# Folded hi/lo matmuls for the later input-projection chunks of the mixing phase, with their Vector-engine evacuation and step count

A Trainium2 kernel in raw Bass, reviewed for correctness before it was run.

## The reference

~~~python
import jax
import jax.numpy as jnp
from jax import lax
import numpy as np
D_MODEL = 1024
BATCH = 1
SEQ = 512
DEPTH = 2
DEC_BATCH = 8
DEC_SEQ = 1
PAST_LEN = 2048
PAGE_SIZE = 128
N_BRANCH = 4
BRANCH_WIDTH = D_MODEL // 2
SC_CONV_W = 3
CF_CONV_W = 31
N_HEADS = 8
N_KV_HEADS = 2
HEAD_DIM = 64
GROUP = N_HEADS // N_KV_HEADS
WINDOW = 128
ATTN_BLOCK = 128
ROPE_THETA = 10000.0
GLA_HEADS = 4
GLA_DK = 64
GLA_DV = BRANCH_WIDTH // GLA_HEADS
GLA_GATE_RANK = 16
GLA_GATE_NORM = 16.0
GLA_CHUNK = 64
D_FF = -(-8 * D_MODEL // (3 * 256)) * 256
NEG_INF = -1e30
RMS_EPS = 1e-6
LN_EPS = 1e-5
IN_SPLITS = (BRANCH_WIDTH, BRANCH_WIDTH, BRANCH_WIDTH,
             BRANCH_WIDTH, BRANCH_WIDTH,
             N_HEADS * HEAD_DIM, N_KV_HEADS * HEAD_DIM, N_KV_HEADS * HEAD_DIM,
             GLA_HEADS * GLA_DK, GLA_HEADS * GLA_DK, GLA_HEADS * GLA_DV,
             GLA_HEADS * GLA_DV, GLA_GATE_RANK,
             N_BRANCH * D_MODEL)
IN_WIDTH = sum(IN_SPLITS)
IN_SPLIT_POINTS = tuple(int(s) for s in np.cumsum(IN_SPLITS)[:-1])
kernel_name = 'hybrid_gated_branch_decoder_step'
def rms_norm(x, g):
    xf = x.astype(jnp.float32)
    y = xf * lax.rsqrt(jnp.mean(xf * xf, axis=-1, keepdims=True) + RMS_EPS)
    return (y * g.astype(jnp.float32)).astype(x.dtype)
def layer_norm(x, g, b):
    xf = x.astype(jnp.float32)
    mu = jnp.mean(xf, axis=-1, keepdims=True)
    xc = xf - mu
    y = xc * lax.rsqrt(jnp.mean(xc * xc, axis=-1, keepdims=True) + LN_EPS)
    return (y * g.astype(jnp.float32) + b.astype(jnp.float32)).astype(x.dtype)
def rope(x, pos):
    half = HEAD_DIM // 2
    inv = ROPE_THETA ** (-jnp.arange(half, dtype=jnp.float32) / half)
    ang = pos.astype(jnp.float32)[:, None] * inv[None, :]
    cos = jnp.cos(ang)[None, :, None, :]
    sin = jnp.sin(ang)[None, :, None, :]
    xf = x.astype(jnp.float32)
    x1, x2 = xf[..., :half], xf[..., half:]
    return jnp.concatenate([x1 * cos - x2 * sin, x2 * cos + x1 * sin], axis=-1).astype(x.dtype)
def causal_dwconv(buf, u, w, b=None):
    width = w.shape[0]
    ucat = jnp.concatenate([buf.astype(u.dtype), u], axis=1)
    y = lax.conv_general_dilated(ucat, w[:, None, :].astype(u.dtype), window_strides=(1,), padding='VALID',
                                 dimension_numbers=('NWC', 'WIO', 'NWC'), feature_group_count=u.shape[-1])
    if b is not None:
        y = y + b
    return y, ucat[:, ucat.shape[1] - (width - 1):]
def sliding_window_attention(q, k, v, k_buf, v_buf, start, sinks):
    B, L = q.shape[0], q.shape[1]
    W = k_buf.shape[1]
    qb_size = min(ATTN_BLOCK, L)
    nb = -(-L // qb_size)
    Lp = nb * qb_size
    pad = ((0, 0), (0, Lp - L), (0, 0), (0, 0))
    new_k_buf = jnp.concatenate([k_buf, k], axis=1)[:, -WINDOW:]
    new_v_buf = jnp.concatenate([v_buf, v], axis=1)[:, -WINDOW:]
    k_all = jnp.concatenate([k_buf, jnp.pad(k, pad)], axis=1)
    v_all = jnp.concatenate([v_buf, jnp.pad(v, pad)], axis=1)
    idx = (jnp.arange(nb) * qb_size)[:, None] + jnp.arange(qb_size + W)[None, :]
    kb = k_all[:, idx]
    vb = v_all[:, idx]
    qb = jnp.pad(q, pad).reshape(B, nb, qb_size, N_KV_HEADS, GROUP, HEAD_DIM)
    s = jnp.einsum('bnqkgd,bnskd->bnkgqs', qb, kb, preferred_element_type=jnp.float32) * (HEAD_DIM ** -0.5)
    qpos = start + jnp.arange(Lp).reshape(nb, qb_size)
    kpos = start - W + idx
    delta = qpos[:, :, None] - kpos[:, None, :]
    valid = (delta >= 0) & (delta < WINDOW) & (kpos[:, None, :] >= 0)
    s = jnp.where(valid[None, :, None, None], s, NEG_INF)
    sink = sinks.astype(jnp.float32).reshape(1, 1, N_KV_HEADS, GROUP, 1)
    m = jnp.maximum(jnp.max(s, axis=-1), sink)
    p = jnp.exp(s - m[..., None])
    denom = jnp.sum(p, axis=-1) + jnp.exp(sink - m)
    p = (p / denom[..., None]).astype(v.dtype)
    o = jnp.einsum('bnkgqs,bnskd->bnqkgd', p, vb).reshape(B, Lp, N_HEADS * HEAD_DIM)[:, :L]
    return o, new_k_buf, new_v_buf
def gla_recurrence(q, k, v, log_a, S0):
    B, L = q.shape[0], q.shape[1]
    C = min(GLA_CHUNK, L)
    n = -(-L // C)
    Lp = n * C
    pad = ((0, 0), (0, Lp - L), (0, 0), (0, 0))
    f32 = jnp.float32
    qf = jnp.pad(q.astype(f32) * (GLA_DK ** -0.5), pad).reshape(B, n, C, GLA_HEADS, GLA_DK)
    kf = jnp.pad(k.astype(f32), pad).reshape(B, n, C, GLA_HEADS, GLA_DK)
    vf = jnp.pad(v.astype(f32), pad).reshape(B, n, C, GLA_HEADS, GLA_DV)
    la = jnp.pad(log_a.astype(f32), pad).reshape(B, n, C, GLA_HEADS, GLA_DK)
    bcum = jnp.cumsum(la, axis=2)
    b_last = bcum[:, :, -1:]
    qe = qf * jnp.exp(bcum)
    ke = kf * jnp.exp(-bcum)
    kd = kf * jnp.exp(b_last - bcum)
    causal = jnp.tril(jnp.ones((C, C), dtype=bool))
    A = jnp.where(causal, jnp.einsum('bnthd,bnshd->bnhts', qe, ke), 0.0)
    o_intra = jnp.einsum('bnhts,bnshv->bnthv', A, vf)
    decay = jnp.exp(b_last[:, :, 0])
    def step(S, inp):
        qe_c, kd_c, v_c, dec_c = inp
        o_c = jnp.einsum('bthd,bhdv->bthv', qe_c, S)
        S = dec_c[..., None] * S + jnp.einsum('bthd,bthv->bhdv', kd_c, v_c)
        return S, o_c
    xs = (jnp.moveaxis(qe, 1, 0), jnp.moveaxis(kd, 1, 0), jnp.moveaxis(vf, 1, 0), jnp.moveaxis(decay, 1, 0))
    S, o_inter = lax.scan(step, S0.astype(f32), xs)
    o = o_intra + jnp.moveaxis(o_inter, 0, 1)
    return o.reshape(B, Lp, GLA_HEADS, GLA_DV)[:, :L], S
def trunk_layer(x, start, sc_buf, cf_buf, k_buf, v_buf, gla_state,
                norm_mix, w_in, conv_short, conv_conf, conv_conf_b, conf_ln_g, conf_ln_b,
                q_norm, k_norm, attn_sinks, w_gla_gate, b_gla_gate, gla_norm, w_branch, w_out,
                norm_ffn, w_ffn_in, w_ffn_out):
    B, L, _ = x.shape
    dt = x.dtype
    xn = rms_norm(x, norm_mix)
    proj = xn @ w_in
    (sc_h, sc_b, sc_c, cf_a, cf_b, aq, ak, av, gq, gk, gv, gg, ga, gates) = jnp.split(proj, IN_SPLIT_POINTS, axis=-1)
    conv_u, new_sc = causal_dwconv(sc_buf, sc_c * sc_h, conv_short)
    o_a = sc_b * conv_u
    c, new_cf = causal_dwconv(cf_buf, cf_a * jax.nn.sigmoid(cf_b), conv_conf, conv_conf_b)
    o_b = jax.nn.silu(layer_norm(c, conf_ln_g, conf_ln_b))
    pos = start + jnp.arange(L)
    q = rope(rms_norm(aq.reshape(B, L, N_HEADS, HEAD_DIM), q_norm), pos)
    k = rope(rms_norm(ak.reshape(B, L, N_KV_HEADS, HEAD_DIM), k_norm), pos)
    v = av.reshape(B, L, N_KV_HEADS, HEAD_DIM)
    o_c, new_k, new_v = sliding_window_attention(q, k, v, k_buf.astype(dt), v_buf.astype(dt), start, attn_sinks)
    log_a = jax.nn.log_sigmoid((ga @ w_gla_gate + b_gla_gate).astype(jnp.float32)) / GLA_GATE_NORM
    o_d, new_S = gla_recurrence(gq.reshape(B, L, GLA_HEADS, GLA_DK), gk.reshape(B, L, GLA_HEADS, GLA_DK),
                                gv.reshape(B, L, GLA_HEADS, GLA_DV), log_a.reshape(B, L, GLA_HEADS, GLA_DK), gla_state)
    o_d = (rms_norm(o_d.astype(dt), gla_norm) * jax.nn.silu(gg.reshape(B, L, GLA_HEADS, GLA_DV))).reshape(B, L, BRANCH_WIDTH)
    branches = jnp.stack([o_a, o_b, o_c, o_d], axis=2)
    branch_d = jnp.einsum('blrc,rcd->blrd', branches, w_branch)
    g = jax.nn.sigmoid(gates.reshape(B, L, N_BRANCH, D_MODEL))
    merged = jnp.einsum('blrd,blrd->bld', g, branch_d)
    x = x + merged @ w_out
    hu = rms_norm(x, norm_ffn) @ w_ffn_in
    h_gate, h_up = jnp.split(hu, 2, axis=-1)
    x = x + (jax.nn.silu(h_gate) * h_up) @ w_ffn_out
    return x, new_sc, new_cf, new_k, new_v, new_S.astype(dt)
def setup_inputs(seed: int = 0) -> dict:
    key = jax.random.key(seed)
    ks = jax.random.split(key, 25)
    f32 = jnp.float32
    def nrm(k, shape, scale):
        return scale * jax.random.normal(k, shape, f32)
    def gain(k, shape):
        return 1.0 + 0.02 * jax.random.normal(k, shape, f32)
    win_buf = min(WINDOW, PAST_LEN)
    return {
        'x_prompt': nrm(ks[0], (BATCH, SEQ, D_MODEL), 1.0),
        'x_sample': nrm(ks[1], (DEC_BATCH, DEC_SEQ, D_MODEL), 1.0),
        'cache_swa_k': nrm(ks[2], (DEPTH, DEC_BATCH, win_buf, N_KV_HEADS, HEAD_DIM), 1.0),
        'cache_swa_v': nrm(ks[3], (DEPTH, DEC_BATCH, win_buf, N_KV_HEADS, HEAD_DIM), 1.0),
        'state_sconv': nrm(ks[4], (DEPTH, DEC_BATCH, SC_CONV_W - 1, BRANCH_WIDTH), 1.0),
        'state_cconv': nrm(ks[5], (DEPTH, DEC_BATCH, CF_CONV_W - 1, BRANCH_WIDTH), 0.5),
        'state_gla': nrm(ks[6], (DEPTH, DEC_BATCH, GLA_HEADS, GLA_DK, GLA_DV), 1.0),
        'norm_mix': gain(ks[7], (DEPTH, D_MODEL)),
        'w_in': nrm(ks[8], (DEPTH, D_MODEL, IN_WIDTH), D_MODEL ** -0.5),
        'conv_short': nrm(ks[9], (DEPTH, SC_CONV_W, BRANCH_WIDTH), SC_CONV_W ** -0.5),
        'conv_conf': nrm(ks[10], (DEPTH, CF_CONV_W, BRANCH_WIDTH), CF_CONV_W ** -0.5),
        'conv_conf_b': nrm(ks[11], (DEPTH, BRANCH_WIDTH), 0.02),
        'conf_ln_g': gain(ks[12], (DEPTH, BRANCH_WIDTH)),
        'conf_ln_b': nrm(ks[13], (DEPTH, BRANCH_WIDTH), 0.02),
        'q_norm': gain(ks[14], (DEPTH, HEAD_DIM)),
        'k_norm': gain(ks[15], (DEPTH, HEAD_DIM)),
        'attn_sinks': nrm(ks[16], (DEPTH, N_HEADS), 0.5),
        'w_gla_gate': nrm(ks[17], (DEPTH, GLA_GATE_RANK, GLA_HEADS * GLA_DK), GLA_GATE_RANK ** -0.5),
        'b_gla_gate': nrm(ks[18], (DEPTH, GLA_HEADS * GLA_DK), 0.1),
        'gla_norm': gain(ks[19], (DEPTH, GLA_DV)),
        'w_branch': nrm(ks[20], (DEPTH, N_BRANCH, BRANCH_WIDTH, D_MODEL), BRANCH_WIDTH ** -0.5),
        'w_out': nrm(ks[21], (DEPTH, D_MODEL, D_MODEL), D_MODEL ** -0.5),
        'norm_ffn': gain(ks[22], (DEPTH, D_MODEL)),
        'w_ffn_in': nrm(ks[23], (DEPTH, D_MODEL, 2 * D_FF), D_MODEL ** -0.5),
        'w_ffn_out': nrm(ks[24], (DEPTH, D_FF, D_MODEL), D_FF ** -0.5),
    }
def reference(x_prompt, x_sample, cache_swa_k, cache_swa_v, state_sconv, state_cconv, state_gla,
              norm_mix, w_in, conv_short, conv_conf, conv_conf_b, conf_ln_g, conf_ln_b,
              q_norm, k_norm, attn_sinks, w_gla_gate, b_gla_gate, gla_norm, w_branch, w_out,
              norm_ffn, w_ffn_in, w_ffn_out):
    dt = x_prompt.dtype
    bp = x_prompt.shape[0]
    zero_sc = jnp.zeros((bp, SC_CONV_W - 1, BRANCH_WIDTH), dt)
    zero_cf = jnp.zeros((bp, CF_CONV_W - 1, BRANCH_WIDTH), dt)
    zero_kv = jnp.zeros((bp, WINDOW, N_KV_HEADS, HEAD_DIM), dt)
    zero_S = jnp.zeros((bp, GLA_HEADS, GLA_DK, GLA_DV), dt)
    yp, ys = x_prompt, x_sample
    sc_p, cf_p, k_p, v_p, S_p = [], [], [], [], []
    sc_s, cf_s, k_s, v_s, S_s = [], [], [], [], []
    for l in range(DEPTH):
        w = (norm_mix[l], w_in[l], conv_short[l], conv_conf[l], conv_conf_b[l], conf_ln_g[l], conf_ln_b[l],
             q_norm[l], k_norm[l], attn_sinks[l], w_gla_gate[l], b_gla_gate[l], gla_norm[l], w_branch[l], w_out[l],
             norm_ffn[l], w_ffn_in[l], w_ffn_out[l])
        yp, a1, a2, a3, a4, a5 = trunk_layer(yp, 0, zero_sc, zero_cf, zero_kv, zero_kv, zero_S, *w)
        sc_p.append(a1); cf_p.append(a2); k_p.append(a3); v_p.append(a4); S_p.append(a5)
        ys, b1, b2, b3, b4, b5 = trunk_layer(ys, PAST_LEN, state_sconv[l], state_cconv[l], cache_swa_k[l],
                                             cache_swa_v[l], state_gla[l], *w)
        sc_s.append(b1); cf_s.append(b2); k_s.append(b3); v_s.append(b4); S_s.append(b5)
    return (yp, ys,
            jnp.stack(sc_p), jnp.stack(sc_s),
            jnp.stack(cf_p), jnp.stack(cf_s),
            jnp.stack(k_p), jnp.stack(k_s),
            jnp.stack(v_p), jnp.stack(v_s),
            jnp.stack(S_p), jnp.stack(S_s))
_drawn_inputs = setup_inputs
def setup_inputs(seed=0):
    import zlib
    import numpy as np
    out = dict(_drawn_inputs(seed))
    spreads = {}
    factors = {'conv_conf_b': 3.066,
     'conf_ln_g': 5.463,
     'conf_ln_b': 6.088,
     'q_norm': 8.0,
     'k_norm': 2.798,
     'attn_sinks': 64.0,
     'gla_norm': 6.8,
     'norm_ffn': 2.971}
    for name, (base, spread) in spreads.items():
        noise = np.random.default_rng([zlib.crc32(name.encode()), seed]).standard_normal(out[name].shape)
        drawn = base * np.exp(spread * noise) if base else spread * noise
        out[name] = jnp.asarray(drawn.astype(out[name].dtype))
    for name, factor in factors.items():
        out[name] = (out[name] * factor).astype(out[name].dtype)
    return out
~~~

## The kernel before

This version passed the check below.

Parts that the change does not touch are left out, as marked.

~~~python
from contextlib import ExitStack
import numpy as np
import concourse.bass as bass
from concourse import mybir
F32 = mybir.dt.float32
F32R = mybir.dt.float32r
U32 = mybir.dt.uint32
ALU = mybir.AluOpType
ACT = mybir.ActivationFunctionType
AX = mybir.AxisListType.X
P = 128
D_MODEL = 1024
SEQ = 512
DEPTH = 2
NS = 8
T = SEQ + NS
TH = T // 2
TA = 256
BW = 512
KD = D_MODEL // P
KB = BW // P
HEAD = 64
GROUP = 4
NKV = 2
WIN = 128
CHUNK = 64
NCHUNK = SEQ // CHUNK
NBLK = SEQ // P
D_FF = 2816
FC = D_FF // P
FA = 12
FB = FC - FA
W1, W2 = 3, 31
RMS_EPS, LN_EPS = 1e-6, 1e-5
NEG = -1e30
C_SCH, C_SCB, C_SCC, C_CFA, C_CFB = 0, 512, 1024, 1536, 2048
C_AQ, C_AK, C_AV, C_GQ, C_GK, C_GV, C_GG, C_GA, C_GATE = 2560, 3072, 3200, 3328, 3584, 3840, 4352, 4864, 4880
SLOTS = []
def _add(kind, *chunks):
    for c in chunks:
        SLOTS.append((kind, c))
for _p in (0, 2):
    _add("cfb", _p, _p + 1)
# ... lines 44 to 47 left out
for _p in (0, 2):
    _add("sch", _p, _p + 1)
    _add("scc", _p, _p + 1)
    _add("scb", _p, _p + 1)
def _gate_steps(r):
    for half in range(2):
        _add(("gate", r), *range(4 * half, 4 * half + 4))
        _add(("branch", r), *range(4 * half, 4 * half + 4))
_gate_steps(0)
_add("gq", 0, 1)
_add("gk", 0, 1)
_add("gv", 0, 1, 2, 3)
_add("ga", 0)
_add("gg", 0, 1, 2, 3)
_gate_steps(2)
_gate_steps(1)
_gate_steps(3)
NSLOT = len(SLOTS)
FIRST = {}
for _n, _k in enumerate(SLOTS):
    FIRST.setdefault(_k[0], _n)
S_AQ, S_AV, S_SCH, S_GATE_A, S_GA, S_GATE_B = (FIRST[k] for k in ("aq", "av", "sch", ("gate", 0), "ga", ("gate", 1)))
TILE_OF = []
_t = 0
for _kind, _c in SLOTS:
    if isinstance(_kind, tuple) and _kind[0] == "branch":
        TILE_OF.append(([_t], (_c % 2) * KB * P))
        _t += _c % 2
    elif _kind == "ga":
        TILE_OF.append(([_t, _t + 1], 0))
        _t += 2
    else:
        TILE_OF.append(([_t], 0))
        _t += 1
TILES_MIX = _t
TILE_LEN = [1024] * TILES_MIX
for _t in TILE_OF[S_GA][0]:
    TILE_LEN[_t] = 512
LAST_USE = {t: n for n, (ts, _) in enumerate(TILE_OF) for t in ts}
TILE_LEN += [1024] * 2
def last_tile(n):
    return TILE_OF[min(n, NSLOT - 1)][0][-1] + (n + 2 >= NSLOT) + (n + 1 >= NSLOT)
UNITS_MIX = TILES_MIX // 2
UNITS_O = KD // 2
UNITS = UNITS_MIX + UNITS_O + FA + KD + FB + KD
VEC_STEPS, ACT_STEPS, POOL_STEPS = 315, 163, 4
N_O = NSLOT
N_F1A = N_O + KD
N_F2A = N_F1A + 2 * FA
N_F1B = N_F2A + KD
N_F2B = N_F1B + 2 * FB
CHUNKS = N_F2B + KD
T_O = TILES_MIX
T_F1A = T_O + KD
T_F2A = T_F1A + 2 * FA
T_F1B = T_F2A + 2 * KD
T_F2B = T_F1B + 2 * FB
ATT = [S_AV + n for n in (7, 9, 12, 14, 16, 19, 21, 23)]
ATP = [S_AV + n for n in (9, 11, 14, 16, 19, 21, 23, 25)]
A_STEPS = len(ATT)
SATT = S_AV + 4
G_VT, G_Z, G_KDT, G_U = S_GA + 1, S_GA + 3, S_GA + 9, S_GA + 13
LN_CONV, LN_SUM, LN_XC, LN_VAR, LN_Y = S_GA - 3, S_GA + 7, S_GA + 8, S_GA + 11, S_GA + 13
G_A = [S_GA + n for n in (15, 19, 21, 23)]
G_S = [S_GA + 26, S_GA + 28]
G_N = S_GA + 30
LO_FIRST = (*range(S_GA + 5, S_GA + 8), *range(G_N, G_N + 6))
TAPS = [(c, w) for w in range(W2) for c in (0, 1)] + [(c, w) for w in range(W2) for c in (2, 3)]
TAPS_AT = {}
_left = len(TAPS)
for _first, _last, _m in ((4, 5, 5), (6, 7, 4), (8, 9, 5), (10, 11, 4), (12, 15, 2), (16, 17, 1), (20, 20, 2),
                          (21, 21, 1), (22, 22, 3), (23, 23, 1), (26, 26, 1), (27, 27, 3), (29, 29, 2), (34, 34, 3),
                          (35, 35, 1), (36, 36, 2), (37, 37, 1), (39, 41, 1), (42, 49, 5), (50, 53, 4)):
    for _n in range(_first, _last + 1):
        TAPS_AT[_n] = min(_m, _left)
        _left -= TAPS_AT[_n]
assert _left == 0, _left
PAR = {}
_at = 0
for _name, _w in (("gffn", KD), ("cs", KB * W1), ("cc", KB * W2), ("ccb", KB), ("lng", KB), ("lnb", KB),
                  ("qn", 1), ("kn", 1), ("sink", NKV * GROUP), ("sink64", 1), ("bg", 2), ("gn", 1), ("wg", 2 * P)):
    PAR[_name] = (_at, _at + _w)
    _at += _w
NPAR = _at
CST = {}
_at = 0
for _name, _w in (("cos", T), ("sin", T), ("amask", 2 * P), ("ident", P), ("ones", P), ("ones64", P),
                  ("eye4", NS // 2)):
    CST[_name] = (_at, _at + _w)
    _at += _w
NCST = _at
def constants():
    c = np.zeros((P, NCST), np.float32)
    half = HEAD // 2
    inv = np.float32(10000.0) ** (-np.arange(half, dtype=np.float32) / np.float32(half))
    pos = np.concatenate([np.arange(SEQ), np.full(NS, 2048)]).astype(np.float32)
    ang = (pos[:, None] * inv[None, :]).astype(np.float32)
    ang = np.tile(ang.T, (4, 1))
    q = np.arange(P)
    def put(name, v):
        a, b = CST[name]
        c[:v.shape[0], a:b] = v
    put("cos", np.cos(ang))
# ... lines 151 to 162 left out
    glam = ((s // CHUNK == t // CHUNK) & (s <= t)).astype(np.uint32)
    tt = np.arange(T)
    scanm = np.tile(((tt % CHUNK != 0) & (tt < SEQ)).astype(np.float32), (P, 1))
    return c, glam, scanm
def build(nc, wt, xt, gm, par, cst, glam_d, scan_d, kc, vc, scst, ccst, gst,
          yt, o_sc, o_scs, o_cc, o_ccs, o_k, o_ks, o_v, o_vs, o_g, o_gs):
    ctx = ExitStack()
    with ctx:
# ... lines 171 to 177 left out
        SL = T * 4
        raw = place("raw", [P, 2, 2048])
        whi = place("whi", [P, 4, 1024], F32R)
        wlo = place("wlo", [P, 4, 1024], F32R)
        xs = place("xs", [P, 2, KD, T], F32R)
        xhi, xlo = xs[:, 0], xs[:, 1]
        rstd = place("rstd", [P, T])
        cs = place("cs", [P, NCST])
        glam = place("glam", [P, P], U32)
# ... lines 187 to 256 left out
        acc = ctx.enter_context(nc.psum_tensor("acc", [P, 2, 1024], F32))
        m4 = ctx.enter_context(nc.psum_tensor("m4", [P, 4, 512], F32))
        def acc_of(slot):
            return acc[:, slot, 512 - TA:512 - TA + T]
        def rest_of(slot):
            return acc[:, slot, 0:TA]
        def flat(t):
# ... lines 264 to 273 left out
        def sem(name):
            s = ctx.enter_context(nc.semaphore(name))
# ... lines 276 to 440 left out
        with nc.Block() as block:
# ... lines 442 to 485 left out
            def _(pe):
                for layer in range(DEPTH):
                    def product(out, a_hi, a_lo, b_hi, b_lo, first, last):
# ... lines 489 to 492 left out
                        return ins
                    def folded(slot, a_hi, a_lo, b, hp, first, last):
                        out, b_hi, b_lo = acc_of(slot), b[:, hp], b[:, 1 - hp]
                        def low():
# ... lines 497 to 507 left out
                        return nc.tensor.matmul(out[:, TA:T], a_lo, b_hi[:, TA:T], start=False, stop=last)
                    def slot_of(n):
                        return (n + layer * CHUNKS) % 2
                    def tile_ready(t):
# ... lines 512 to 519 left out
                    def side(n):
# ... lines 521 to 535 left out
                        if n == S_AV + 3:
                            pe.wait_ge(s["acc_out"], at("acc_out", layer) + S_AV + 1)
                            pe.wait_ge(s["qk_ln"], at("qk_ln", layer) + 5)
                            for b in range(NBLK):
# ... lines 540 to 649 left out
                        for b in range(NBLK):
                            if n == G_A[b] + 1:
# ... lines 652 to 660 left out
                                for p in range(2):
                                    for cc in range(2):
# ... lines 663 to 667 left out
                                        for hh in range(2):
                                            r = slice(hh * HEAD, hh * HEAD + HEAD)
                                            ins = nc.tensor.matmul(m4[:, 2 + hh, o:o + CHUNK], sh[r, ch - 1, p],
                                                                   gq[r, p, t0:t0 + CHUNK], start=False, stop=cc == 1,
                                                                   skip_group_check=True)
                                ins.then_inc(s["ga_o"], 1)
                        for b in range(NBLK):
                            if n == G_A[b]:
# ... lines 676 to 679 left out
                                for p in range(2):
                                    for hh in range(2):
                                        r = slice(hh * HEAD, hh * HEAD + HEAD)
                                        ins = nc.tensor.matmul(m4[:, hh, p * P:p * P + P], gk[r, p, b * P:b * P + P],
                                                               gq[r, p, b * P:b * P + P], start=True, stop=True)
                                ins.then_inc(s["ga_a"], 1)
                        for p in range(2):
# ... lines 687 to 700 left out
                            if n == G_S[p] + 1:
                                pe.wait_ge(s["gs_s"], at("gs_s", layer) + p + 1)
                                pe.wait_ge(s["gqz_done"], at("gqz_done", layer) + 1)
                                for b in range(NS):
                                    cols = slice(b % 4 * 32, b % 4 * 32 + 32)
                                    ins = nc.tensor.matmul(m4[cols, 2, 0:P], gqz[:, p, b], s0[p][:, b], start=b < 4,
                                                           stop=b >= 4)
# ... lines 708 to 710 left out
                                if p:
                                    pe.wait_ge(s["gs_g"], at("gs_g", layer) + 1)
                                nc.tensor.transpose(m4[:, 3, 0:P], o16, ident)\
                                    .then_inc(s["gs_t"], 1)
                        h = n - G_N
                        if 0 <= h < 4:
                            pe.wait_ge(s["gn_sq"], at("gn_sq", layer) + h + 1)
                            if h == 0:
                                pe.wait_ge(s["gs_s"], at("gs_s", layer) + 2)
                            if h == 1:
                                pe.wait_ge(s["gs_g"], at("gs_g", layer) + 2)
                            if h >= 2:
                                pe.wait_ge(s["gn_r"], at("gn_r", layer) + h - 1)
                            sum_over_channels(2 * (h % 2), [tmp[:, 2]], "gn_mm")
                    done = 0
                    order = {0: 0, 2: 1, 1: 2, 3: 3}
                    for n in range(2):
                        if layer:
                            pe.wait_ge(s["acc_out"], at("acc_out", layer) + n - 1)
                        tile_ready(n)
                    for k in range(KD):
                        if k == KD - 1:
                            side(0)
                        pe.wait_ge(s["xlo_done"], at("xlo_done", layer) - KD + k + 1)
                        for n in range(2):
                            w = slice(k * P, k * P + P)
                            ins = product(acc_of(slot_of(n)), whi[:, n, w], wlo[:, n, w], xhi[:, k], xlo[:, k],
                                          k == 0, k == KD - 1)
                            if k == KD - 1:
                                ins.then_inc(s["acc_done"], 1)
                    side(1)
                    for n, (kind, c) in enumerate(SLOTS):
                        if n < 2:
                            continue
                        pe.wait_ge(s["acc_out"], at("acc_out", layer) + n - 1)
                        tiles, off = TILE_OF[n]
                        tile_ready(tiles[-1])
                        if isinstance(kind, tuple) and kind[0] == "branch":
                            i, buf = order[kind[1]], kind[1] in (1, 2)
                            for k in range(KB):
                                if c == 0:
                                    pe.wait_ge(s["o_split"], at("o_split", layer) + 4 * i + k + 1)
                                w = slice(off + k * P, off + k * P + P)
                                ins = product(acc_of(slot_of(n)), whi[:, tiles[0] % 4, w], wlo[:, tiles[0] % 4, w],
                                              ohi[buf][:, k], olo[buf][:, k], k == 0, k == KB - 1)
                        else:
                            per = KD // len(tiles)
                            for k in range(KD):
                                t = tiles[k // per] % 4
                                w = slice((k % per) * P, (k % per) * P + P)
                                ins = product(acc_of(slot_of(n)), whi[:, t, w], wlo[:, t, w], xhi[:, k], xlo[:, k],
                                              k == 0, k == KD - 1)
                        ins.then_inc(s["acc_done"], 1)
                        side(n)
                    def whole(n, t, e, b, hp, ready=None, first=0, parity=0):
                        pe.wait_ge(s["acc_out"], at("acc_out", layer) + n - 1)
                        tile_ready(t)
                        ts = (e + first) % 4
                        for k in range(KD):
                            if ready is not None:
                                pe.wait_ge(s[ready], at(ready, layer) + k + 1)
                            w = slice(k * P, k * P + P)
                            ins = folded(slot_of(parity), whi[:, ts, w], wlo[:, ts, w], b(k), hp, k == 0, k == KD - 1)
                        ins.then_inc(s["acc_done"], 1)
                    def of_x(k):
                        return xs[:, :, k]
                    def of_m(k):
                        return ms[:, :, k * T:k * T + T]
                    for e in range(2):
                        pe.wait_ge(s["acc_out"], at("acc_out", layer) + N_O + e - 1)
                        tile_ready(T_O + e)
                    for ks in (range(KD - 1), range(KD - 1, KD)):
                        for e in range(2):
                            for k in ks:
                                pe.wait_ge(s["m_split"], at("m_split", layer) + k + 1)
                                w = slice(k * P, k * P + P)
                                ins = folded(slot_of(N_O + e), whi[:, (T_O + e) % 4, w], wlo[:, (T_O + e) % 4, w],
                                             of_m(k), 1, k == 0, k == KD - 1)
                            if ks[-1] == KD - 1:
                                ins.then_inc(s["acc_done"], 1)
                    for e in range(2, 4):
                        whole(N_O + e, T_O + e, e, of_m, 1, None, T_O, N_O + e)
                    with pe.Fori(1, KD // 4) as i:
                        for e in range(4):
                            whole(i * 4 + (N_O + e), i * 4 + (T_O + e), e, of_m, 1, None, T_O, N_O + e)
                    def ffn_in(n0, t0, count, first_half):
                        whole(n0, t0, 0, of_x, 0, "xlo_done" if first_half else None, t0, n0)
                        if first_half:
                            pe.wait_ge(s["ss_done"], at("ss_done", layer) + KD)
                            sum_over_channels(0, [ssum], "ss_mm")
                        for e in range(1, 4):
# ... lines 802 to 805 left out
                    def ffn_out(n0, t0, count, before):
                        half = count // 2
                        def chunk(n, t, e, ready):
                            pe.wait_ge(s["acc_out"], at("acc_out", layer) + n - 1)
                            tile_ready(t + 1)
                            for k in range(count):
                                if ready:
                                    pe.wait_ge(s["h_lo"], at("h_lo", layer) + before + k + 1)
                                ts = (2 * e + k // half + t0) % 4
                                w = slice((k % half) * P, (k % half) * P + P)
                                ins = folded(slot_of(n0 + e), whi[:, ts, w], wlo[:, ts, w], hs[:, :, k], 0,
                                             k == 0, k == count - 1)
                            ins.then_inc(s["acc_done"], 1)
# ... lines 819 to 828 left out
            def _(a):
# ... lines 830 to 832 left out
                for t in range(2):
                    nc.scalar.activation(whi[:, t], raw[:, 0, t * 1024:t * 1024 + 1024], ACT.Copy)\
                        .then_inc(s["hi_done"], 1)
                a.wait_ge(s["gm_in"], 16)
# ... lines 837 to 844 left out
                for layer in range(DEPTH):
# ... lines 846 to 1045 left out
                    for n, (kind, c) in enumerate(SLOTS):
# ... lines 1047 to 1054 left out
                        if kind == "cfb" or gate or kind == "gg":
                            a.wait_ge(s["acc_out"], at("acc_out", layer) + n + 1)
                            dst = tmp[:, c % 2] if kind == "gg" else gt[:, c % 4 if gate else c % 2]
                            sigmoid(dst, gg[:, c] if kind == "gg" else dst, "e_done")
                        if kind in ("aq", "ak"):
                            i = n - S_AQ
                            a.wait_ge(s["acc_out"], at("acc_out", layer) + n + 1)
                            if i:
                                a.wait_ge(s["qk_ss"], at("qk_ss", layer) + i)
# ... lines 1064 to 1076 left out
                    for i in range(UNITS_O):
                        ahead(i // 2, i % 2, N_O, 2, 1024, T_O // 2, T_O)
                        for j in range(2 * i, 2 * i + 2):
                            a.wait_ge(s["acc_out"], at("acc_out", layer) + N_O + j + 1)
                            act(xhi[:, j], x[:, j], name="xhi_done", scale=par_("gffn", j))
                    def ffn_in(n0, t0, count, before, next_len, first_half):
                        def unit(i, e, length):
                            if isinstance(i, int) and i == 0 and e == 0 and first_half:
                                ahead(i, e, n0, 2, length, t0 // 2, t0, length if length < 1024 else 1024)
                                a.wait_ge(s["ss_mm"], at("ss_mm", layer) + 2)
                                rsqrt(halves(rstd[:]), m_halves(0), 1.0 / D_MODEL, RMS_EPS, "rstd_ln", "rstd_done")
                            else:
                                ahead(i, e, n0, 2, length, t0 // 2, t0, length if length < 1024 else 1024)
                            j = i * 2 + (e + before + 1)
                            a.wait_ge(s["acc_out"], at("acc_out", layer) + i * 4 + (n0 + 2 * e + 1))
                            nc.scalar.activation(gt[:, 2 * e + 1], gt[:, 2 * e], ACT.Exp, scale=-1.0)\
                                .then_inc(s["h_x"], 1)
# ... lines 1094 to 1109 left out
                    def ffn_out(n0, t0, count, last):
                        length = count // 2 * P
                        if not last:
                            with a.Fori(0, KD // 2 - 1) as i:
                                for e in range(2):
# ... lines 1115 to 1119 left out
                        for j in range(KD):
                            off = length if j < KD - 1 else 1024
                            ahead(j // 2, j % 2, n0, 1, off, t0 // 2, t0, off)
                            a.wait_ge(s["acc_out"], at("acc_out", layer) + n0 + j + 1)
                            a.dma_start(yt[:, j], x[:, j]).then_inc(y_out, 16)
                            act(xhi[:, j], x[:, j], name="xhi_done", scale=gmix[:, j:j + 1])
# ... lines 1126 to 1133 left out
            def _(dve):
                nc.vector.memset(small[:], 0.0)
                for t in range(2):
                    dve.wait_ge(s["hi_done"], t + 1)
                    nc.vector.tensor_tensor(wlo[:, t], raw[:, 0, t * 1024:t * 1024 + 1024], whi[:, t].bitcast(F32),
                                            ALU.subtract).then_inc(s["lo_done"], 1)
                def square_in(k):
                    dve.wait_ge(s["ss_sq"], k + 1)
                    if k == 0:
                        nc.vector.tensor_copy(ssum[:], tmp[:, 0]).then_inc(s["ss_done"], 1)
                    else:
                        dve.wait_ge(s["ss_done"], k)
                        nc.vector.tensor_tensor(ssum[:], ssum[:], tmp[:, k % 3], ALU.add).then_inc(s["ss_done"], 1)
                dve.wait_ge(s["gm_in"], 16)
                for k in range(KD):
                    dve.wait_ge(s["xhi_done"], k + 1)
                    nc.vector.scalar_tensor_tensor(out=xlo[:, k], in0=x[:, k], scalar=gmix[:, k:k + 1],
                                                   in1=xhi[:, k].bitcast(F32), op0=ALU.mult, op1=ALU.subtract)\
                        .then_inc(s["xlo_done"], 1)
                    if k:
                        square_in(k - 1)
                square_in(KD - 1)
                for layer in range(DEPTH):
                    st = Steps(dve, "vec_order", layer)
                    def tt(out, in0, in1, op, name=None):
                        return st(nc.vector.tensor_tensor(out, in0, in1, op), name)
                    def stt(out, in0, scalar, in1, op0, op1, name=None):
                        return st(nc.vector.scalar_tensor_tensor(out=out, in0=in0, scalar=scalar, in1=in1, op0=op0,
                                                                 op1=op1), name)
                    def lo(e, ts, length, t, off=0):
                        dve.wait_ge(s["hi_done"], at("hi_done", layer) + t - 1)
                        nc.vector.tensor_tensor(wlo[:, ts, 0:length], raw[:, e, off:off + length],
                                                whi[:, ts, 0:length].bitcast(F32), ALU.subtract)\
                            .then_inc(s["lo_done"], 1)
                    def mix_lo(t):
                        lo((t // 2) % 2, t % 4, TILE_LEN[t], t, (t % 2) * 1024)
                    def x_lo(k, gain, count):
                        dve.wait_ge(s["xhi_done"], at("xhi_done", layer) + count)
                        stt(xlo[:, k], x[:, k], gain, xhi[:, k].bitcast(F32), ALU.mult, ALU.subtract,
                            "xlo_done")
                    def split(out, in_, hi_, name, ready):
                        dve.wait_ge(s[ready[0]], at(ready[0], layer) + ready[1])
                        tt(out, in_, hi_.bitcast(F32), ALU.subtract, name)
                    def slot_of(n):
                        return (n + layer * CHUNKS) % 2
                    def out_of(n, dst, name="acc_out"):
                        dve.wait_ge(s["acc_done"], at("acc_done", layer) + n + 1)
                        return tt(dst, acc_of(slot_of(n)), rstd[:], ALU.mult, "acc_out")
                    dve.wait_ge(cst_in, 48)
                    zero = [st(nc.vector.memset(cfu[:, :, 0:W2 - 1], 0.0))]
                    lo_next = [2]
                    tap = [0]
                    tap_points = {}
                    written = {}
                    exp_index, exp_at = {}, {}
                    for n, (kind, c) in enumerate(SLOTS):
                        if kind in ("cfb", "gg") or (isinstance(kind, tuple) and kind[0] == "gate"):
                            exp_index[n] = len(exp_index) + 1
                            exp_at[kind, c] = exp_index[n]
                    adds = [0]
                    def gla_tmp(p):
                        return (tmp[:, 2], ge[:]) if p == 0 else (tmp[:, 0], tmp[:, 1])
                    def side(n):
                        if n == 4:
                            dve.wait_ge(s["par_in"], at("par_in", layer) + 16)
                        if SLOTS[n - 1][0] == "scb":
                            c = SLOTS[n - 1][1]
                            split(olo[0][:, c], sct[:, c % 2], ohi[0][:, c], "o_split", ("o_hi", c + 1))
                        if SLOTS[n - 1][0] == "gg":
                            c = SLOTS[n - 1][1]
                            dve.wait_ge(s["e_done"], at("e_done", layer) + exp_index[n - 1])
                            tt(gg[:, c], gg[:, c], tmp[:, c % 2], ALU.mult, "gg_done")
                        c = n - (S_AQ + 4)
                        if 0 <= c < 5:
                            v = q[:, c] if c < GROUP else kt[:]
                            dve.wait_ge(s["qk_r"], at("qk_r", layer) + c + 1)
                            if c:
                                st.need(("qk_out", c))
                            r1 = tt(halves(gt[:, 2]), m_halves(2), halves(sinm), ALU.mult, "qk_rot")
                            r2 = tt(v, v, cosm, ALU.mult)
                            st.need(r1, r2)
                            tt(v, v, gt[:, 2], ALU.add, "qk_out")
                        c = n - (S_AQ + 2)
                        if 0 <= c < 5:
                            v = q[:, c] if c < GROUP else kt[:]
                            dve.wait_ge(s["qk_rn"], at("qk_rn", layer) + c + 1)
                            stt(v, v, par_("qn" if c < GROUP else "kn"), gt[:, 1], ALU.mult, ALU.mult, "qk_n")
                        if n == SATT:
                            st.need(("qk_out", 5))
                            dve.wait_ge(s["kts_in"], at("kts_in", layer) + 16)
                            dve.wait_ge(s["qz_zero"], at("qz_zero", layer) + 1)
                            st(nc.vector.tensor_copy(kts[:, :, WIN - 1], kt[:, SEQ:T]))
                            for kv in range(NKV):
                                r = slice(kv * HEAD, kv * HEAD + HEAD)
                                for j in range(2):
                                    o = j * NS + kv * GROUP
# ... lines 1230 to 1233 left out
                        if n == SATT + 1:
# ... lines 1235 to 1237 left out
                            st.need(st(nc.vector.reduce_max(smax, sprob[:], AX)))
                            st.need(tt(smax, smax, par_("sink64"), ALU.max))
                            st(nc.vector.tensor_scalar(snmax, smax, -1.0, None, ALU.mult), "s_sub")
                        if n == SATT + 2:
                            dve.wait_ge(s["s_exp"], at("s_exp", layer) + 1)
                            st.need(tt(slsum, slsum, sesink, ALU.add))
                            st.need(st(nc.vector.reciprocal(srl, slsum)))
                            st(nc.vector.tensor_scalar(sprob[:], sprob[:], srl, None, ALU.mult), "s_p")
# ... lines 1246 to 1250 left out
                        if n == SATT + 4:
                            dve.wait_ge(s["s_pv"], at("s_pv", layer) + 1)
                            for kv in range(NKV):
                                r = slice(kv * HEAD, kv * HEAD + HEAD)
                                o = m4[r, 3, 0:NS * NS].rearrange("p (b v g) -> p v g b", b=NS, v=NKV)
                                st(nc.vector.tensor_copy(q[r, :, SEQ:T], o[:, kv]), "s_out")
                        for g in range(NBLK * NKV):
                            blk = g // 2
                            sinks = par_("sink", 0, NKV * GROUP).rearrange("p (v h) -> p v h", v=NKV)\
                                [:, :, g % 2 * 2:g % 2 * 2 + 2]
                            w = slice(0 if blk else P, 2 * P)
                            width = w.stop - w.start
                            if n == ATT[g] + 1:
# ... lines 1264 to 1269 left out
                                for b in range(2):
                                    sc_ = m4[:, b].rearrange("p (h n) -> p h n", h=2)[:, :, w]
                                    r = stt(prob[:, 2 * b:2 * b + 2, w], sc_, HEAD ** -0.5, mask, ALU.mult, ALU.add)
                                st.need(r)
                                st.need(st(nc.vector.reduce_max(rmax, prob[:, :, w], AX)))
                                rmax2 = rmax.rearrange("p (v h) -> p v h", v=NKV)
                                st.need(tt(rmax2, rmax2, sinks, ALU.max))
                                tt(esink.rearrange("p (v h) -> p v h", v=NKV), sinks, rmax2, ALU.subtract)
                                st(nc.vector.tensor_scalar(nmax, rmax, -1.0, None, ALU.mult), "a_max")
# ... lines 1279 to 1521 left out
                    def folded_add(xj, slot, chunk):
                        nc.vector.tensor_tensor(xj, xj, acc_of(slot), ALU.add).then_inc(s["acc_fold"], 1)
                        dve.wait_ge(s["acc_fold"], at("acc_fold", layer) + chunk + (1 - N_O))
                        nc.vector.tensor_tensor(xj[:, 0:TA], xj[:, 0:TA], rest_of(slot), ALU.add)\
                            .then_inc(s["acc_out"], 1)
                    dve.wait_ge(s["x_in"], at("x_in", layer) + 16)
                    for j in range(KD):
                        ahead(j // 4, (j // 2) % 2, 1024, T_O, j % 2)
                        dve.wait_ge(s["acc_done"], at("acc_done", layer) + N_O + j + 1)
                        folded_add(x[:, j], slot_of(N_O + j), N_O + j)
                        dve.wait_ge(s["acc_out"], at("acc_out", layer) + N_O + j + 1)
                        x_lo(j, par_("gffn", j), j + 1)
                    def folded_scale(dst, slot, chunk, n0, before):
                        head, tail = dst[:, 0:TA], dst[:, TA:T]
                        nc.vector.tensor_copy(head, rest_of(slot)).then_inc(s["acc_rest"], 1)
                        nc.vector.tensor_tensor(tail, acc_of(slot)[:, TA:T], rstd[:, TA:T], ALU.mult)
                        dve.wait_ge(s["acc_rest"], at("acc_rest", layer) + chunk + (2 * before + 1))
                        nc.vector.tensor_tensor(head, acc_of(slot)[:, 0:TA], head, ALU.add).then_inc(s["acc_fold"], 1)
                        dve.wait_ge(s["acc_fold"], at("acc_fold", layer) + chunk + (n0 - N_O + 1))
                        nc.vector.tensor_tensor(head, head, rstd[:, 0:TA], ALU.mult).then_inc(s["acc_out"], 1)
                    def ffn_in(n0, t0, count, before, next_len, first_half):
                        def unit(i, e, length):
# ... lines 1544 to 1558 left out
                            folded_scale(r, slot_of(n0 + 2 * e + 1), i * 4 + (2 * e + 1), n0, before)
                            dve.wait_ge(s["acc_out"], at("acc_out", layer) + i * 4 + (n0 + 2 * e + 2))
                            nc.vector.tensor_tensor(t, t, r, ALU.mult).then_inc(s["h_h"], 1)
                            dve.wait_ge(s["h_hi"], at("h_hi", layer) + j)
# ... lines 1563 to 1599 left out
            def _(g):
                for layer in range(DEPTH):
# ... lines 1602 to 1613 left out
                    for n, (kind, c) in enumerate(SLOTS):
# ... lines 1615 to 1618 left out
                        if kind in (("branch", 2), ("branch", 1)):
                            g.wait_ge(s["acc_out"], at("acc_out", layer) + n + 1)
                            st(nc.gpsimd.tensor_tensor(mg[:, c], mg[:, c], gt[:, c % 4], ALU.add), "add_done")
                        if n == LN_Y + KB + 2:
                            g.wait_ge(s["ln_o"], at("ln_o", layer) + KB)
                            nc.gpsimd.memset(gqz[:], 0.0).then_inc(s["gqz_zero"], 1)
                    def square_add(g, xj, e, done):
                        nc.gpsimd.tensor_tensor(tmp[:, e], xj, xj, ALU.mult).then_inc(s["ss_sq"], 1)
                        g.wait_ge(s["ss_sq"], at("ss_sq", layer) + done + 1)
                        g.wait_ge(s["ss_done"], at("ss_done", layer) + done)
                        nc.gpsimd.tensor_tensor(ssum[:], ssum[:], tmp[:, e], ALU.add).then_inc(s["ss_done"], 1)
                    for j in range(KD):
                        g.wait_ge(s["acc_out"], at("acc_out", layer) + N_O + j + 1)
                        if j == 0:
                            nc.gpsimd.tensor_tensor(tmp[:, 0], x[:, 0], x[:, 0], ALU.mult).then_inc(s["ss_sq"], 1)
                            g.wait_ge(s["ss_sq"], at("ss_sq", layer) + 1)
                            nc.gpsimd.tensor_copy(ssum[:], tmp[:, 0]).then_inc(s["ss_done"], 1)
                        else:
                            square_add(g, x[:, j], j % 2, j)
                    g.wait_ge(s["acc_out"], at("acc_out", layer) + N_F2B + 1)
                    nc.gpsimd.tensor_tensor(tmp[:, 0], x[:, 0], x[:, 0], ALU.mult).then_inc(s["ss_sq"], 1)
                    g.wait_ge(s["ss_sq"], at("ss_sq", layer) + KD + 1)
                    nc.gpsimd.tensor_copy(ssum[:], tmp[:, 0]).then_inc(s["ss_done"], 1)
                    g.wait_ge(s["acc_out"], at("acc_out", layer) + N_F2B + 2)
                    square_add(g, x[:, 1], 1, KD + 1)
                    with g.Fori(1, KD // 2) as i:
                        for e in range(2):
                            g.wait_ge(s["acc_out"], at("acc_out", layer) + i * 2 + (N_F2B + e + 1))
                            square_add(g, column(x, i * 2 + e), e, i * 2 + (KD + e))
        nc.all_engine_barrier(sems_to_clear=range(first_sem.num, last_sem.num + 1))
# ... lines 1649 to 1652 left out
def lay_out(inputs):
# ... lines 1654 to 1706 left out
    put("qn", np.tile(f["q_norm"], (1, NKV))[:, :, None])
    put("kn", np.tile(f["k_norm"], (1, NKV))[:, :, None])
    put("sink", np.broadcast_to(f["attn_sinks"][:, None, :], (DEPTH, P, NKV * GROUP)))
    sinks = np.zeros((DEPTH, 4, 32, 1), np.float32)
    sinks[:, :, 0:2 * NS] = np.tile(f["attn_sinks"], (1, 2))[:, None, :, None]
# ... lines 1712 to 1729 left out
_OUTS = [("yt", (P, KD, T)), ("o_sc", (DEPTH, P, KB, W1 - 1)), ("o_scs", (DEPTH, P, W1 - 1, KB, NS)),
# ... lines 1731 to 1733 left out
def kernel(**inputs):
# ... lines 1735 to 1738 left out
    ins = [nc.dram_tensor("in_" + k, list(v.shape), mybir.dt.from_np(v.dtype), kind="ExternalInput").ap()
           for k, v in arrays.items()]
    outs = [nc.dram_tensor(k, list(shape), F32, kind="ExternalOutput").ap() for k, shape in _OUTS]
# ... lines 1742 to 1759 left out
~~~

## The change

The later chunks of the mixing projection should use the same `folded` matmul scheme that the output and FFN projections already use. In that scheme the first 256 token columns leave one partial product in `rest_of(slot)` and the other in `acc_of(slot)`. A list `FOLDED` selects every chunk from the GLA queries onward except `ga` and the branch products. `out_of` adds the two partial sums on the Vector engine before it scales by `rstd`, and `VEC_STEPS` grows to cover the extra ordered steps.

~~~diff
--- before.py
+++ after.py
@@ -89,9 +89,9 @@
     return TILE_OF[min(n, NSLOT - 1)][0][-1] + (n + 2 >= NSLOT) + (n + 1 >= NSLOT)
 UNITS_MIX = TILES_MIX // 2
 UNITS_O = KD // 2
 UNITS = UNITS_MIX + UNITS_O + FA + KD + FB + KD
-VEC_STEPS, ACT_STEPS, POOL_STEPS = 315, 163, 4
+VEC_STEPS, ACT_STEPS, POOL_STEPS = 417, 163, 4
 N_O = NSLOT
 N_F1A = N_O + KD
 N_F2A = N_F1A + 2 * FA
 N_F1B = N_F2A + KD
@@ -101,8 +101,9 @@
 T_F1A = T_O + KD
 T_F2A = T_F1A + 2 * FA
 T_F1B = T_F2A + 2 * KD
 T_F2B = T_F1B + 2 * FB
+FOLDED = [n for n, (kind, _) in enumerate(SLOTS) if n >= S_GATE_A + 16 and kind != "ga" and kind[0] != "branch"]
 ATT = [S_AV + n for n in (7, 9, 12, 14, 16, 19, 21, 23)]
 ATP = [S_AV + n for n in (9, 11, 14, 16, 19, 21, 23, 25)]
 A_STEPS = len(ATT)
 SATT = S_AV + 4
@@ -752,8 +753,13 @@
                                     pe.wait_ge(s["o_split"], at("o_split", layer) + 4 * i + k + 1)
                                 w = slice(off + k * P, off + k * P + P)
                                 ins = product(acc_of(slot_of(n)), whi[:, tiles[0] % 4, w], wlo[:, tiles[0] % 4, w],
                                               ohi[buf][:, k], olo[buf][:, k], k == 0, k == KB - 1)
+                        elif n in FOLDED:
+                            for k in range(KD):
+                                w = slice(k * P, k * P + P)
+                                ins = folded(slot_of(n), whi[:, tiles[0] % 4, w], wlo[:, tiles[0] % 4, w], xs[:, :, k], 0,
+                                             k == 0, k == KD - 1)
                         else:
                             per = KD // len(tiles)
                             for k in range(KD):
                                 t = tiles[k // per] % 4
@@ -1177,9 +1183,16 @@
                     def slot_of(n):
                         return (n + layer * CHUNKS) % 2
                     def out_of(n, dst, name="acc_out"):
                         dve.wait_ge(s["acc_done"], at("acc_done", layer) + n + 1)
-                        return tt(dst, acc_of(slot_of(n)), rstd[:], ALU.mult, "acc_out")
+                        if n not in FOLDED:
+                            return tt(dst, acc_of(slot_of(n)), rstd[:], ALU.mult, "acc_out")
+                        head, tail = dst[:, 0:TA], dst[:, TA:T]
+                        r = st(nc.vector.tensor_copy(head, rest_of(slot_of(n))))
+                        tt(tail, acc_of(slot_of(n))[:, TA:T], rstd[:, TA:T], ALU.mult)
+                        st.need(r)
+                        st.need(tt(head, acc_of(slot_of(n))[:, 0:TA], head, ALU.add))
+                        return tt(head, head, rstd[:, 0:TA], ALU.mult, "acc_out")
                     dve.wait_ge(cst_in, 48)
                     zero = [st(nc.vector.memset(cfu[:, :, 0:W2 - 1], 0.0))]
                     lo_next = [2]
                     tap = [0]
~~~

## The check

The check is the build for the chip, then a run in the instruction-level simulator with its race detector on. The run must end, and the outputs must be finite and agree with the reference within bounds. The ways it can end:

A. it passes
B. a data race: two accesses to the same memory (SBUF, PSUM or DRAM) that nothing orders, a PSUM bank conflict among them
C. a semaphore race: a wait that different increments can meet, or an increment or clear that is not ordered with a wait and can change what the wait sees
D. deadlock or hang: instructions wait on each other for ever, whether the build finds the cycle, the simulator stops, or the run times out
E. NaN or inf turns up in an output or on the way
F. wrong values: finite, but they differ from the reference by more than the check allows
G. a read of memory that was never written or still holds another tile's data, or an access out of bounds
H. the build refuses the kernel: no space, an operand or instruction that the hardware rules do not allow, or a check of the builder such as low-precision accumulation
I. the chip stops the program with an error

## The review, before the run

**PSUM geometry.** `acc` is `[P, 2, 1024]`, so each slot has two banks. `acc_of` is columns 256 to 776 and `rest_of` is columns 0 to 256. The head and the rest share the first bank and the tail is in the second. FFN chunks already use this layout through `whole(..., of_x, 0, ...)`. The new call `folded(slot_of(n), ..., xs[:, :, k], 0, k == 0, k == KD - 1)` has the same operands and the same hi position. Safe.

**Weights.** Every selected chunk has one 1024-wide tile, so `w = slice(k * P, k * P + P)` on `tiles[0] % 4` is the slice that the old branch computed with `per = 8`. `ga`, which has two tiles, is excluded. `kind[0] != "branch"` is harmless on string kinds. `tile_ready(tiles[-1])` still precedes the matmuls. Safe.

**Slot reuse.** PE waits on `acc_out` at `n - 1` before it refills a slot. In the folded path `acc_out` rises only with the last multiply, after the copy, tail and add on the same in-order engine. `folded_scale` already leaves its tail without an `acc_out` increment in the same way. The PE then works in the other slot's banks, so no bank conflict is added. Safe.

**Order inside `out_of`.** The copy to `head` precedes the add through `st.need(r)`. The add precedes the final multiply through `st.need(tt(...))`. Each Vector instruction takes at most one PSUM tensor input, as the Trainium skill's "PSUM — Partial Sum Buffer" requires. `dst` is first written by the copy, after the same waits as before. Safe.

**Which chunks fold, and which consumers know it.** From `S_GATE_A + 16` onward, `FOLDED` holds gq 2, gk 2, gv 4, gg 4 and three sets of 8 gates, which is 36 chunks. Every one of them now needs `rest_of` added. The diff teaches only `out_of` to do that, so any selected chunk evacuated by another expression on `acc_of` loses a partial product.

**Step count.** A folded `out_of` issues four stepped instructions in place of one, and the last keeps the name `acc_out`. That is three more steps per chunk, whether or not named steps count. If all 36 chunks went through `out_of`, the increase would be 36 × 3 = 108, giving 423. The change writes 417, an increase of 102 = 34 × 3. If that number matches what the builder emits, exactly two folded chunks do not pass through `out_of`.

The natural pair is `gq`. The reference scales the GLA queries by `GLA_DK ** -0.5`. A single `scalar_tensor_tensor` of `acc_of`, that constant and `rstd` would evacuate and scale at once, with no call to `out_of`. That code lies in the omitted lines, so this is an inference from the count. `gk` is the only other pair that starts in this range, and it has no such scale.

**Consequence.** For `gq` with hi at index 0, moving `xs[:, :, k]` puts the hi×hi product in the head of `acc_of` and hi×lo in `rest_of`. An evacuation that reads only `acc_of` gives queries for tokens 0 to 255 without their hi×lo term. Tokens 256 to 519 stay right. All reads hit written memory and all semaphores still count, so neither the race detector nor a finiteness test sees it. `o_d` goes wrong for half of the prompt, and `yt` and the second layer follow.

**If 417 is instead a miscount.** With 423 real steps, layer 1's base would be six too low and its waits would pass early. A builder assertion might also stop it. An increment of exactly 34 × 3 looks like a measured count rather than a guess, so this is less likely.

**Numerics.** Adding the two partial sums in fp32 before `rstd` matches the FFN path. Safe.

The place that deserves the least trust is the `FOLDED` membership of `gq` against its evacuation.

Chances: A 0.11, B 0.06, C 0.02, D 0.03, E 0.01, F 0.69, G 0.02, H 0.05, I 0.01.

Forecast: F.

## The result

The version failed with a data race.

~~~text
RaceCondition: Single-core race (core 0)
READ(cacc_72) without proper synchronization with prior op WRITE(cacc_72) which is DVE instruction #1158, but this READ is only synchronized with DVE instructions through #1155.
Prior Instruction I-17359 : DVE TensorScalarPtr wait:S[vec_order]>=418 out=[dt.float32@cacc_72_set:[[2080, 128], [1, 512]]] in=[dt.float32@cfu_70_set:[[2168, 128], [1, 512]], dt.float32@pr_57_set+20:[[426, 128], [1, 1]], dt.float32@pr_57_set+144:[[426, 128], [1, 1]]] op0=AluOpType.mult reverse0=False op1=AluOpType.add reverse1=False apply_transpose=False is_tensor_scalar_addr=False is_scalar_tensor_tensor=False is_tensor_tensor_scan=False negate_second_output=False  update:S[vec_order]++1
Current Instruction I-17364 : DVE TensorScalarPtr wait:S[vec_order]>=421 out=[dt.float32@cacc_72_set:[[2080, 128], [1, 512]]] in=[dt.float32@cfu_70_set+1:[[2168, 128], [1, 512]], dt.float32@pr_57_set+21:[[426, 128], [1, 1]], dt.float32@cacc_72_set:[[2080, 128], [1, 512]]] op0=AluOpType.mult reverse0=False op1=AluOpType.add reverse1=False apply_transpose=False is_tensor_scalar_addr=False is_scalar_tensor_tensor=True is_tensor_tensor_scan=False negate_second_output=False  update:S[vec_order]++1
~~~

## The repair

A later version passed the same check. Against the failing version:

~~~diff
--- before.py
+++ after.py
@@ -84,19 +84,19 @@
 for _t in TILE_OF[S_GA][0]:
     TILE_LEN[_t] = 512
 LAST_USE = {t: n for n, (ts, _) in enumerate(TILE_OF) for t in ts}
 TILE_LEN += [1024] * 2
 def last_tile(n):
     return TILE_OF[min(n, NSLOT - 1)][0][-1] + (n + 2 >= NSLOT) + (n + 1 >= NSLOT)
 UNITS_MIX = TILES_MIX // 2
 UNITS_O = KD // 2
 UNITS = UNITS_MIX + UNITS_O + FA + KD + FB + KD
-VEC_STEPS, ACT_STEPS, POOL_STEPS = 417, 163, 4
+VEC_STEPS, ACT_STEPS, POOL_STEPS = 423, 163, 4
 N_O = NSLOT
 N_F1A = N_O + KD
 N_F2A = N_F1A + 2 * FA
 N_F1B = N_F2A + KD
 N_F2B = N_F1B + 2 * FB
 CHUNKS = N_F2B + KD
 T_O = TILES_MIX
 T_F1A = T_O + KD
 T_F2A = T_F1A + 2 * FA
~~~

## Why

The cause is the constant in `VEC_STEPS, ACT_STEPS, POOL_STEPS = 417, 163, 4`. It does not match the number of ordered Vector-engine steps that the changed `out_of` emits.

**The count.** `_gate_steps(0)` appends 16 slots, so `n >= S_GATE_A + 16` begins at `gq`. From there `FOLDED` takes gq 2, gk 2, gv 4, gg 4 and the gates of branches 2, 1 and 3, which are 8 each. `ga` and the branch products are excluded. The sum is 36.

A folded `out_of` issues four steps where one stood: the copy, the tail multiply, the add and the final multiply. The last keeps the name `acc_out`. Each folded chunk therefore adds three, and 315 + 36 × 3 = 423. The failing version has 417, which is six short.

**How the message comes about.** `Steps(dve, "vec_order", layer)` is built once per layer. Its body is not printed, but the waits in the message fit a base of `layer * VEC_STEPS`.

The first step of a layer is `zero = [st(nc.vector.memset(cfu[:, :, 0:W2 - 1], 0.0))]`. The prior instruction reads `cfu` from its first column and waits for `S[vec_order]>=418`, which is 417 + 1. That is layer 1's memset under the short base. The current instruction reads the `cacc` range that the prior one wrote and waits for 421, which is 417 + 4. So the prior write is step 4 of layer 1.

Layer 0 really leaves the semaphore at 423. Step 4 of layer 1 raises it to 427. A wait for 421 was already met by layer 0's 421st increment, so it does not wait for the write. The detector sees the read covered only through DVE instruction #1155, while the write is #1158.

Layer 0 has base 0 and is right. In layer 1 every wait computed from this base is met six steps early. The convolution taps are simply where the checker first meets a dependence that no other semaphore covers.

**The repair.** It is one line: 417 becomes 423. Under the same base the two waits become 424 and 427, so the second tap of that channel block waits for the increment of the write it reads. This is a cure, because the waits again name the steps that produce their data. The repair touches neither `FOLDED`, nor the `elif n in FOLDED` branch on PE, nor the four instructions in `out_of`. As the repaired version passed, those parts pass the check as written.

The pass also shows that all 36 chunks contribute their three steps, `gq` included. Only 423 agrees with 36 × 3.

**Not settled.** The evidence does not show which steps of layer 1 are numbers 2 and 3. It does not show which other wait provides the coverage up to #1155, nor whether the failing run would have given wrong values had it continued.

## On a chip

Harm is likely. The Trainium skill's page "VectorE: DVE Perf Modes" reports that without a semaphore a Vector instruction can read stale data from the Vector instruction just before it, and back-to-back pairs in layer 1 that rely on `st.need`, such as `reciprocal(srl, slsum)` and the `tensor_scalar` scaled by `srl` right after it, lose their effective wait. The reported pair itself may escape, since `TAPS` puts a tap of channel block 1 between the two and that page says one intervening Vector instruction removed the effect; no chip run is shown.

## The review in hindsight

The review worked out the true cause and then set it aside. It counted 36 folded chunks, reached 423, and wrote "With 423 real steps, layer 1's base would be six too low and its waits would pass early." That is the fault, and it leads to letter B, which was given 0.06.

The wrong step was "An increment of exactly 34 × 3 looks like a measured count rather than a guess, so this is less likely." Divisibility by three fits a per-chunk cost of three. It does not show that 34 was the right number of chunks. From there the review inferred a separate `gq` evacuation that no printed line contains, and rested 0.69 on it.

The evacuation lines are left out, so the two explanations could not be fully separated by reading. What was printed still favoured the miscount: `FOLDED` names its exceptions explicitly, `ga` and the branch products, and its length gives 423 if every chunk in it goes through `out_of`. A hand-written constant that disagrees with a count from the code is evidence against the constant.

## What to carry to other kernels

When a change adds ordered steps to a helper and a hand-kept total serves as the next layer's semaphore base, recount the total as calls emitted, loops unrolled, times extra steps and compare it with the constant. A total that is too small leaves the first layer correct and lets the waits of the next one be met by old increments, which here appeared as a data race far from the edited lines. If the constant and the count disagree, suspect the constant before supposing unseen code that would reconcile them.
